# A change to a kernel

A Trainium2 kernel in Tile for eight cores. Each change is traced through the code before it is run; then its result is given, and at the end why.

## The inputs

From the reference program:

~~~python
D_MODEL = 1024
BATCH = 1
SEQ = 1024
DEPTH = 2
CHUNK = 64
N_A = max(1, DEPTH // 2)
N_B = DEPTH - N_A
GDN_HEADS = 8
GDN_HEAD_DIM = 128
GDN_WIDTH = GDN_HEADS * GDN_HEAD_DIM
CONV_WIDTH = 4
SB_HEADS = 16
SB_HEAD_DIM = 64
SB_WIDTH = SB_HEADS * SB_HEAD_DIM
Q_BLOCK = 128
EPS = 1e-6
kernel_name = "yoco_gdn_stickbreaking_trunk"
_drawn_inputs = setup_float32
def setup_float32(seed: int = 0) -> dict:
    key = jax.random.key(0)
    ks = jax.random.split(key, 24)
    D = D_MODEL
    nrm = lambda k, shape, s: jax.random.normal(k, shape, jnp.float32) * s
    dt = jnp.exp(jax.random.uniform(ks[8], (N_A, GDN_HEADS), minval=np.log(1e-3), maxval=np.log(1e-1)))
    return {
        "x": nrm(ks[0], (BATCH, SEQ, D), 1.0),
        "c": nrm(ks[1], (BATCH, D), 1.0),
        "norm_g": 1.0 + nrm(ks[2], (DEPTH, D), 0.02),
        "w_ada": nrm(ks[3], (DEPTH, D, 3 * D), 0.5 * D ** -0.5),
        "b_ada": nrm(ks[4], (DEPTH, 3 * D), 0.02),
        "w_in_a": nrm(ks[5], (N_A, D, 4 * GDN_WIDTH + 2 * GDN_HEADS), D ** -0.5),
        "conv_w_a": nrm(ks[6], (N_A, CONV_WIDTH, 3 * GDN_WIDTH), CONV_WIDTH ** -0.5),
        "a_log_a": jnp.log(jax.random.uniform(ks[7], (N_A, GDN_HEADS), minval=1.0, maxval=16.0)),
        "dt_bias_a": dt + jnp.log(-jnp.expm1(-dt)),
        "o_gain_a": 1.0 + nrm(ks[9], (N_A, GDN_HEAD_DIM), 0.02),
        "w_out_a": nrm(ks[10], (N_A, GDN_WIDTH, D), GDN_WIDTH ** -0.5),
        "kv_norm_g": 1.0 + nrm(ks[11], (D,), 0.02),
        "w_ada_kv": nrm(ks[12], (D, 2 * D), 0.5 * D ** -0.5),
        "b_ada_kv": nrm(ks[13], (2 * D,), 0.02),
        "w_kv": nrm(ks[14], (D, 2 * SB_WIDTH), D ** -0.5),
        "k_gain": 1.0 + nrm(ks[15], (SB_HEAD_DIM,), 0.02),
        "w_in_b": nrm(ks[16], (N_B, D, 2 * SB_WIDTH), D ** -0.5),
        "q_gain_b": 1.0 + nrm(ks[17], (N_B, SB_HEAD_DIM), 0.02),
        "w_out_b": nrm(ks[18], (N_B, SB_WIDTH, D), SB_WIDTH ** -0.5),
    }
def setup_float32(seed=0):
    import zlib
    import numpy as np
    out = dict(_drawn_inputs(seed))
    spreads = {}
    factors = {'norm_g': 7.725,
     'b_ada': 2.929,
     'o_gain_a': 8.0,
     'kv_norm_g': 8.0,
     'b_ada_kv': 8.0,
     'k_gain': 8.0,
     'q_gain_b': 8.0}
    for name, (base, spread) in spreads.items():
        noise = np.random.default_rng([zlib.crc32(name.encode()), seed]).standard_normal(out[name].shape)
        drawn = base * np.exp(spread * noise) if base else spread * noise
        out[name] = __import__('jax').numpy.asarray(drawn.astype(out[name].dtype))
    for name, factor in factors.items():
        out[name] = (out[name] * factor).astype(out[name].dtype)
    return out
def setup_inputs():
    return {k: jnp.asarray(v).astype(jnp.bfloat16) for k, v in setup_float32(0).items()}
~~~

## The kernel

This version passes the check below. Parts that the changes do not touch are left out, as marked.

~~~python
from concourse import mybir
import concourse.bass as bass
from concourse.libnrt import get_dma_mask_from_physical
from concourse.replica_groups import PhysicalAddress, logical_to_physical_core_id
ACT = mybir.ActivationFunctionType
OP = mybir.AluOpType
AX = mybir.AxisListType
ET_ = mybir.EngineType
BF = mybir.dt.bfloat16
HF = mybir.dt.float16
F32 = mybir.dt.float32
G8 = [list(range(8))]
AXES = ("core_a", "core_b", "hbm")
def input_shard_spec():
    return {
        "w_ada": (None, None, AXES),
        "w_ada_kv": (None, AXES),
        "a_log_a": (None, AXES),
        "dt_bias_a": (None, AXES),
    }
def kernel(tc, ins, outs):
    nc = tc.nc
    with tc.manual_schedule(engines={ET_.PE, ET_.SP, ET_.Pool, ET_.DVE, ET_.Activation}):
        body(tc, nc, ins, outs)
def phys_of(arm, rank):
    chip = arm.logical - arm.logical % 8
    return logical_to_physical_core_id(chip + rank, arm.node_id_4, trn_type="TRN2")
def to_root(arm, rank):
    return PhysicalAddress.from_phys(phys_of(arm, rank), node_id=arm.node_id_4)
def engines_of(arm, rank):
    return get_dma_mask_from_physical(int(arm) % 128, phys_of(arm, rank))
def arrivals(arm):
    here = phys_of(arm, 0)
    return sum(bin(get_dma_mask_from_physical(phys_of(arm, r), here)).count("1") for r in range(8))
def run_interleaved(main, fill, n=1):
    for _ in main:
        for _ in range(n):
            next(fill, None)
    for _ in fill:
        pass
def body(tc, nc, ins, outs):
    V, S, P, T, Y = nc.vector, nc.scalar, nc.gpsimd, nc.tensor, nc.sync
    out = outs[0]
    pools = {}
    def open_pool(name, **kw):
        cm = tc.sbuf_pool(name=name, **kw)
        pools[name] = cm
        return cm.__enter__()
    def close_pool(name):
        pools.pop(name).__exit__(None, None, None)
    sb = open_pool("sb", bufs=1)
    wk = open_pool("wk", bufs=2)
# ... lines 53 to 55 left out
    def bank(dt=F32, n=None):
        return pp.tile([128, n or (512 if dt == F32 else 1024)], dt, name="b", tag="b")
    def t_(shape, dt, name, tag=None, pool=None, at=None):
        if at is None:
            return (pool or sb).tile(shape, dt, name=name, tag=tag or name)
        return pa.tile(shape, dt, name=name, tag=tag or name, offset=at)
    def flat(ap):
        return ap.rearrange("p a b -> p (a b)")
    def after(ins_, dep, reason):
        tc.add_manual_dep(ins_.ins, dep.ins.name, mybir.DependencyInfo(mybir.DependencyClass.Sync, mybir.DependencyReason.DATA), reason=reason)
    O_X = 0
    O_H = O_X + 16384
    O_W = O_H + 16384
    O_A0 = O_W + 8256
    O_PRE = O_A0 + 6144
    O_ACT = O_PRE + 6336
    O_DG = O_ACT + 6144
    O_ET = O_DG + 3072
    O_M1 = O_ET + 4096
    O_STG = O_M1 + 10240
    O_G0 = O_STG + 6144
    O_TH = O_G0 + 2048
    x = ins["x"]
    def rows(ap):
        return ap.rearrange("(a b) -> a b", b=128)
    RC = t_([8, 128], BF, "RC", at=O_PRE + 4096)
    Y.dma_start(out=RC[:], in_=rows(ins["c"][0, :]))
# ... lines 83 to 92 left out
    def load_x(i):
        return Y.dma_start(out=xt[i][:], in_=x[0, 128 * i : 128 * i + 128, :])
    for i in range(4):
        load_x(i)
    zer = t_([128, 512], BF, "zer", at=O_PRE + 2048 * 3)
    V.memset(zer[:], 0.0)
    def warm(n, w=512, src=None):
        wb = bank()
        z = zer if src is None else src
        for _ in range(n):
            T.matmul(wb[:, 0:w], lhsT=z[:, 0:128], rhs=z[:, 0:w], start=True, stop=True)
# ... lines 104 to 109 left out
    P.affine_select(out=idn[:], in_=idn[:], pattern=[[-1, 128]], compare_op=OP.not_equal, fill=1.0, base=0, channel_multiplier=1)
# ... lines 111 to 116 left out
    U = t_([128, 128], BF, "U")
    P.affine_select(out=U[:], in_=ones[:], pattern=[[1, 128]], compare_op=OP.is_ge, fill=0.0, base=0, channel_multiplier=-1)
    NU = t_([128, 128], BF, "NU")
    P.tensor_scalar(NU[:], U[:], -1.0, None, OP.mult)
    SU = t_([128, 128], HF, "SU")
    P.affine_select(out=SU[:], in_=ones[:], pattern=[[1, 128]], compare_op=OP.is_ge, fill=0.0, base=-1, channel_multiplier=-1)
    z1 = wk.tile([128, 128], BF, name="dgt", tag="dgt", bufs=4)
    P.memset(z1[:], 0.0)
    mpos = t_([128, 128], BF, "mpos")
    P.affine_select(out=mpos[:], in_=z1[:], pattern=[[1, 128]], compare_op=OP.is_ge, fill=1e30, base=0, channel_multiplier=-1)
    mkeep = t_([128, 128], BF, "mkeep")
    P.affine_select(out=mkeep[:], in_=z1[:], pattern=[[-1, 128]], compare_op=OP.is_ge, fill=-1e9, base=-1, channel_multiplier=1)
    masks = {}
    def make_mask(b_):
        m = wk.tile([128, 64], HF, name="mw", tag="mw")
        n2 = 64 // b_
        P.memset(m[:], 1.0)
        mv = m[:].rearrange("p (g j) -> p g j", j=b_)
        P.affine_select(out=mv, in_=mv, pattern=[[-2 * b_, n2], [0, b_]], compare_op=OP.is_ge, fill=0.0, base=-b_, channel_multiplier=1)
        P.affine_select(out=mv, in_=mv, pattern=[[2 * b_, n2], [0, b_]], compare_op=OP.is_ge, fill=0.0, base=2 * b_ - 1, channel_multiplier=-1)
        m4 = t_([128, 256], HF, f"mm{b_}")
        P.tensor_copy(m4[:].rearrange("p (a b) -> p a b", a=4), m[:].unsqueeze(1).to_broadcast([128, 4, 64]))
        masks[b_] = m4
# ... lines 140 to 150 left out
    LV = (1, 2, 4, 8, 16, 32, 64)
# ... lines 152 to 157 left out
    dt32 = t_([128, 2], F32, "dt32")
    xs = [t_([128, 1024], HF, f"xs{i}", at=O_STG + 2048 * i if i < 3 else O_M1 + 2048 * (i - 3)) for i in range(8)]
    def rsqrt_(o, i_, scale):
        n = i_.shape[1]
        P.tensor_scalar(o, i_, scale, 1e-6, OP.mult, OP.add)
        P.tensor_tensor(o, o, mhalf[:, 0:n], OP.pow)
# ... lines 164 to 176 left out
    def behind(d, dep=None):
        after(d, trig0 if dep is None else dep, "behind a send")
    for i in range(4, 8):
        behind(load_x(i), rs_op)
# ... lines 181 to 183 left out
    RCW = t_([12, 128], BF, "RCW")
    cw = ins["conv_w_a"][0, :, :]
    for qi in (1, 0, 2):
        behind(Y.dma_start(out=RCW[4 * qi : 4 * qi + 4, :], in_=cw[:, bass.ds(pid * 128 + 1024 * qi, 128)]))
    dtf = t_([128, 2], BF, "sc2")
    behind(Y.dma_start(out=dtf[:, 0:1], in_=ins["a_log_a"][0:1, 0:1].to_broadcast([128, 1])))
# ... lines 190 to 200 left out
    rsx = mod0[:, :, 3]
    m0 = t_([128, 24], F32, "m0")
    sc0 = t_([128, 8], F32, "sc0")
    def scale_x(i, eng):
        if eng is S:
            S.activation(xs[i][:], xt[i][:], ACT.Copy, scale=mod0[:, i, 3:4])
            return
        eng.tensor_scalar(xs[i][:], xt[i][:], mod0[:, i, 3:4], None, OP.mult)
    for b_ in LV:
        make_mask(b_)
    scale_x(0, V)
    scale_x(1, S)
    scale_x(2, V)
    V.tensor_tensor(m0[:].rearrange("p (r j) -> p r j", j=3), mod0[:, :, 0:3], RT0[:, 0:24].rearrange("p (r j) -> p r j", j=3), OP.add)
    V.scalar_tensor_tensor(sc0[:], m0[:, 8:16], 1.0, RT0[:, 24:32], OP.add, OP.mult)
    scale_x(4, V)
    scale_x(3, S)
    hT = [[t_([128, 512], HF, f"hT{k}_{hh}", at=O_H + 8192 * hh + 1024 * k) for k in range(8)] for hh in range(2)]
    def trans_x(hh):
        bs = [bank(HF) for _ in range(4)]
        for i in range(4):
            for k in range(8):
                c0 = 512 * (k % 2) + 128 * i
                T.transpose(bs[k // 2][:, c0 : c0 + 128], xs[4 * hh + i][:, 128 * k : 128 * k + 128], idh[:])
            if hh == 0:
                warm(1)
        return bs
    def evac_x(hh, b, g, eng):
        for k in (2 * g, 2 * g + 1):
            src = b[:, 512 * (k % 2) : 512 * (k % 2) + 512]
            if eng is S:
                S.activation(hT[hh][k][:], src, ACT.Identity, scale=sc0[:, k : k + 1], bias=m0[:, k : k + 1])
            else:
                V.tensor_scalar(hT[hh][k][:], src, sc0[:, k : k + 1], m0[:, k : k + 1], OP.mult, OP.add)
    bx0 = trans_x(0)
    evac_x(0, bx0[0], 0, S)
# ... lines 237 to 245 left out
    RTC = t_([128, 12], F32, "RTC")
# ... lines 247 to 254 left out
    R = t_([64, 128], BF, "R")
# ... lines 256 to 268 left out
    dcv = [t_([128, 4, 128], HF, f"dcv{q}", at=O_DG + 1024 * q) for q in range(3)]
    def taps(q):
        for j in range(4):
            P.tensor_scalar(dcv[q][:, j, :], idn[:], RTC[:, 4 * q + j : 4 * q + j + 1], None, OP.mult)
    taps(1)
    gates = [t_([128, 1024], HF, "gate0", at=O_G0)]
    def gate_gen(gi, mm, eng):
        for hh in range(2):
            b = bank()
            for i in range(4):
                k = 4 * hh + i
                dgt = wk.tile([128, 128], HF, name="dgt", tag="dgt", bufs=4)
                eng.tensor_scalar(dgt[:], idn[:], mm[:, 16 + k : 17 + k], None, OP.mult)
                T.matmul(b[:, 128 * i : 128 * i + 128], lhsT=ones[:], rhs=dgt[:], start=True, stop=True)
            S.copy(gates[gi][:, 512 * hh : 512 * hh + 512], b[:])
            yield
    Xs, XTs = [], []
    for h in range(2):
        for nm, l in (("X", Xs), ("XT", XTs)):
            t = t_([128, 4, 128], HF, f"{nm}s{h}", at=O_X + 12288 + 2048 * (nm == "X") + 1024 * h)
            V.tensor_copy(t[:], idh[:].unsqueeze(1).to_broadcast([128, 4, 128]))
            l.append(t)
    pre = [[t_([128, 515], HF, f"pre{qi}_{hh}", at=O_PRE + 1056 * (3 * hh + qi)) for qi in range(3)] for hh in range(2)]
    act = [[t_([128, 512], HF, f"act{qi}_{hh}", at=O_ACT + 1024 * (3 * hh + qi)) for qi in range(3)] for hh in range(2)]
    for q in range(3):
        V.memset(pre[0][q][:, 0:3], 0.0)
    zs = t_([128, 8, 128], HF, "zs", at=O_A0 + 4096)
    zab = t_([128, 8, 2], F32, "zab")
    zbanks = {}
    def th_tile(n=512):
        return wk.tile([128, n], F32, name="th", tag="th")
    def zab_proj(hh):
        for i2 in range(2):
            b = bank()
            for i in range(2):
                c0 = 128 * (2 * i2 + i)
                for k in range(8):
                    T.matmul(b[:, 130 * i : 130 * i + 130], lhsT=hT[hh][k][:, c0 : c0 + 128], rhs=wz[:, k, :], start=(k == 0), stop=(k == 7))
            b3 = b[:, 0:260].rearrange("p (a c) -> p a c", c=130)
            t0 = 4 * hh + 2 * i2
            V.tensor_copy(zab[:, t0 : t0 + 2, :], b3[:, :, 128:130])
            zbanks[t0] = b3
    def zsilu(t0):
        b3 = zbanks.pop(t0)[:, :, 0:128]
        th = th_tile(256)
        t3 = th[:].rearrange("p (a c) -> p a c", a=2)
        S.activation(t3, b3, ACT.Tanh, scale=0.5)
        V.scalar_tensor_tensor(zs[:, t0 : t0 + 2, :], t3, 1.0, b3, OP.add, OP.mult)
    def proj(hh, qi, eng):
        b = bank()
        for k in range(8):
            T.matmul(b[:], lhsT=wq3[qi][:, k, :], rhs=hT[hh][k][:], start=(k == 0), stop=(k == 7))
            if k % 2 == 1:
                yield
        (S.copy if eng is S else V.tensor_copy)(pre[hh][qi][:, 3:515], b[:])
        if hh == 0:
            P.tensor_copy(pre[1][qi][:, 0:3], pre[0][qi][:, 512:515])
    def conv(hh, qi):
        b = bank()
        for j in range(4):
            T.matmul(b[:], lhsT=dcv[qi][:, j, :], rhs=pre[hh][qi][:, j : j + 512], start=(j == 0), stop=(j == 3))
            if j % 2 == 1:
                yield
        th = th_tile()
        S.activation(th[:], b[:], ACT.Tanh, scale=0.5)
        yield
        V.scalar_tensor_tensor(act[hh][qi][:], th[:], 1.0, b[:], OP.add, OP.mult)
    def run(g):
        for _ in g:
            pass
    beta = t_([128, 8], F32, "beta")
    ya = t_([128, 8], F32, "ya")
    zab_proj(0)
    zsilu(0)
    zsilu(2)
    run(proj(0, 1, S))
    gg = gate_gen(0, m0, P)
    zab_proj(1)
    S.activation(ya[:], zab[:, :, 1], ACT.Softplus, bias=dt32[:, 1:2])
    ghi = t_([128, 8], BF, "ghi")
    V.tensor_scalar(ghi[:], ya[:], ea[:, 0:1], None, OP.mult)
    glo = t_([128, 8], BF, "glo")
    V.scalar_tensor_tensor(glo[:], ya[:], ea[:, 0:1], ghi[:], OP.mult, OP.subtract)
    S.activation(beta[:], zab[:, :, 0], ACT.Tanh, scale=0.5)
    P.tensor_scalar(beta[:], beta[:], 0.5, 0.5, OP.mult, OP.add)
    k1 = proj(1, 1, V)
    run(k1)
    k0c = conv(0, 1)
    run(k0c)
    b = bank()
    T.matmul(b[:, 0:8], lhsT=U[:], rhs=ghi[:], start=True, stop=False)
    T.matmul(b[:, 0:8], lhsT=U[:], rhs=glo[:], start=False, stop=True)
    T.matmul(b[:, 8:16], lhsT=ones[:], rhs=ghi[:], start=True, stop=False)
    T.matmul(b[:, 8:16], lhsT=ones[:], rhs=glo[:], start=False, stop=True)
    eg2 = t_([128, 16], F32, "eg2")
    S.activation(eg2[:], b[:, 0:16], ACT.Exp, scale=-1.0)
    eg, egl = eg2[:, 0:8], eg2[:, 8:16]
    gc = t_([128, 8], F32, "gc")
    V.tensor_copy(gc[:], b[:, 0:8])
    kd0 = t_([128, 8], F32, "kd0")
    V.tensor_sub(kd0[:], gc[:], b[:, 8:16])
    S.activation(kd0[:], kd0[:], ACT.Exp)
    ET = [t_([128, 4, 128], HF, f"ET{h}", at=O_ET + 1024 * h) for h in range(2)]
    ETs = [t_([128, 4, 128], HF, f"ETs{h}", at=O_ET + 2048 + 1024 * h) for h in range(2)]
    def decay(h):
        b = bank()
        for i in range(4):
            n = 4 * h + i
            o = b[:, 128 * i : 128 * i + 128]
            hi, lo = ghi[:, n : n + 1].to_broadcast([128, 128]), glo[:, n : n + 1].to_broadcast([128, 128])
            T.matmul(o, lhsT=hi, rhs=U[:], start=True, stop=False)
            T.matmul(o, lhsT=lo, rhs=U[:], start=False, stop=False)
            T.matmul(o, lhsT=NU[:], rhs=hi, start=False, stop=False)
            T.matmul(o, lhsT=NU[:], rhs=lo, start=False, stop=False)
            T.matmul(o, lhsT=idn[:], rhs=mpos[:], start=False, stop=True)
        S.activation(flat(ET[h][:]), b[:], ACT.Exp, scale=-1.0)
        V.tensor_tensor(ETs[h][:], ET[h][:], SU[:].unsqueeze(1).to_broadcast([128, 4, 128]), OP.mult)
    decay(0)
    next(gg, None)
    next(gg, None)
    next(gg, None)
    taps(0)
    taps(2)
    k1c = conv(1, 1)
    run(k1c)
    ss = t_([128, 16], F32, "ss")
    nb2 = t_([128, 8], F32, "nb2")
    rk = t_([128, 8], F32, "rk")
    ik = t_([128, 8], F32, "ik")
    brk = t_([128, 8], F32, "brk")
    nbrk = t_([128, 8], F32, "nbrk")
    kd = t_([128, 8], F32, "kd")
    HT = {}
    for j, nm in enumerate(("NT", "ke", "kdec", "Qd", "attT", "dM")):
        HT[nm] = [t_([128, 4, 128], HF, f"{nm}{h}", at=O_X + 2048 * j + 1024 * h) for h in range(2)]
    HT["vb"] = [t_([128, 4, 128], HF, f"vb{h}", at=O_A0 + 1024 * h) for h in range(2)]
    for j, nm in enumerate(("u", "wn", "MT", "QT", "og")):
        HT[nm] = [t_([128, 4, 128], HF, f"{nm}{h}", at=O_H + 2048 * j + 1024 * h) for h in range(2)]
    Sb = [t_([128, 128], HF, f"Sb{n}", at=O_A0 + 2048 + 256 * n) for n in range(8)]
    ogT = t_([128, 8, 128], HF, "ogT", at=O_PRE)
    so = t_([128, 8], F32, "so")
    e2 = t_([128, 8], F32, "e2")
    fr = t_([128, 8], F32, "fr")
    RT = t_([128, 64], F32, "RT")
    def bc(ap, n=4):
        return ap.unsqueeze(2).to_broadcast([128, n, 128])
    def v4(b):
        return b[:, 0:512].rearrange("p (a b) -> p a b", a=4)
    def sumsq(h, qi, eng):
        a_ = act[h][qi]
        sq = wk.tile([128, 512], HF, name="sq", tag="sq")
        eng.tensor_tensor(sq[:], a_[:], a_[:], OP.mult)
        b = bank(n=8)
        for i in range(4):
            T.matmul(b[:, i : i + 1], lhsT=sq[:, 128 * i : 128 * i + 128], rhs=ones[:, 0:1], start=True, stop=True)
        o = 8 * (qi == 0) + 4 * h
        V.tensor_scalar(ss[:, o : o + 4], b[:, 0:4], 4e-6, None, OP.add)
    def gram(h):
        c4 = slice(4 * h, 4 * h + 4)
        ak = act[h][1]
        b = bank()
        for i in range(4):
            T.matmul(b[:, 128 * i : 128 * i + 128], lhsT=ak[:, 128 * i : 128 * i + 128], rhs=ak[:, 128 * i : 128 * i + 128], start=True, stop=True)
        sumsq(h, 1, V)
        V.reciprocal(nb2[:, c4], ss[:, c4])
        V.scalar_tensor_tensor(nb2[:, c4], nb2[:, c4], -1.0, beta[:, c4], OP.mult, OP.mult)
        for i in range(4):
            V.scalar_tensor_tensor(HT["NT"][h][:, i, :], b[:, 128 * i : 128 * i + 128], nb2[:, 4 * h + i : 4 * h + i + 1], ETs[h][:, i, :], OP.mult, OP.mult)
        P.tensor_tensor(rk[:, c4], ss[:, c4], mhalf[:, 0:4], OP.pow)
        P.tensor_tensor(ik[:, c4], ss[:, c4], rk[:, c4], OP.mult)
        P.tensor_scalar(ik[:, c4], ik[:, c4], 0.5, None, OP.mult)
        P.tensor_tensor(brk[:, c4], beta[:, c4], rk[:, c4], OP.mult)
        P.tensor_scalar(nbrk[:, c4], brk[:, c4], -1.0, None, OP.mult)
        P.tensor_tensor(kd[:, c4], kd0[:, c4], rk[:, c4], OP.mult)
    def trans4(a_):
        b = bank(HF, n=512)
        for i in range(4):
            T.transpose(b[:, 128 * i : 128 * i + 128], a_[:, 128 * i : 128 * i + 128], idh[:])
        return v4(b)
    def scale4(dst, src, sc, h):
        for i in range(4):
            S.activation(dst[:, i, :], src[:, i, :], ACT.Copy, scale=sc[:, 4 * h + i : 4 * h + i + 1])
    def prep_k(h):
        c4 = slice(4 * h, 4 * h + 4)
        bk = trans4(act[h][1])
        yield
        scale4(HT["ke"][h], bk, eg, h)
        V.tensor_tensor(HT["kdec"][h][:], bk, bc(kd[:, c4]), OP.mult)
        for i in range(4):
            P.tensor_scalar(HT["dM"][h][:, i, :], idh[:], egl[:, 4 * h + i : 4 * h + i + 1], None, OP.mult)
        yield
    def prep_v(h):
        c4 = slice(4 * h, 4 * h + 4)
        bv = trans4(act[h][2])
        yield
        V.tensor_tensor(HT["vb"][h][:], bv, bc(ik[:, c4]), OP.mult)
    def prep_q(h):
        c4 = slice(4 * h, 4 * h + 4)
        aq, ak, av = act[h]
        b = bank()
        for i in range(4):
            T.matmul(b[:, 128 * i : 128 * i + 128], lhsT=ak[:, 128 * i : 128 * i + 128], rhs=aq[:, 128 * i : 128 * i + 128], start=True, stop=True)
        yield
        for i in range(4):
            V.scalar_tensor_tensor(HT["attT"][h][:, i, :], b[:, 128 * i : 128 * i + 128], rk[:, 4 * h + i : 4 * h + i + 1], ET[h][:, i, :], OP.mult, OP.mult)
        bq = trans4(aq)
        yield
        scale4(HT["Qd"][h], bq, eg, h)
        yield
        sumsq(h, 0, V)
        V.tensor_scalar(e2[:, c4], ss[:, 8 + 4 * h : 12 + 4 * h], 4.0 * 128 * 1e-6, None, OP.mult)
    def cols(t, lb, par):
        return t.rearrange("p a (g h j) -> p (a g) h j", h=2, j=lb)[:, :, par, :]
    def cols1(t, lb, par):
        return t.rearrange("p (g h j) -> p g h j", h=2, j=lb)[:, :, par, :]
    def solve_level(h, l):
        lb = LV[l]
        NT, X, XT = HT["NT"][h], Xs[h], XTs[h]
        b = bank(n=256)
        for i in range(4):
            T.matmul(b[:, 64 * i : 64 * i + 64], lhsT=NT[:, i, :], rhs=cols1(X[:, i, :], lb, 0), start=True, stop=True)
        Yt = Ys[h]
        V.tensor_tensor(cols(Yt[:], lb, 0), b[:].rearrange("p (g j) -> p g j", j=lb), masks[lb][:].rearrange("p (g j) -> p g j", j=lb), OP.mult)
        yield
        b2 = bank(n=256)
        for i in range(4):
            T.matmul(b2[:, 64 * i : 64 * i + 64], lhsT=Yt[:, i, :], rhs=cols1(XT[:, i, :], lb, 1), start=True, stop=True)
        if lb < 64:
            b3 = bank(n=256)
            for i in range(4):
                o = b3[:, 64 * i : 64 * i + 64]
                T.matmul(o, lhsT=idh[:], rhs=cols1(X[:, i, :], lb, 0), start=True, stop=False)
                T.matmul(o, lhsT=XT[:, i, :], rhs=cols1(Yt[:, i, :], lb, 0), start=False, stop=True)
        xo_ = cols(XT[:], lb, 1)
        V.scalar_tensor_tensor(xo_, b2[:].rearrange("p (g j) -> p g j", j=lb), ev[:, l : l + 1], xo_, OP.mult, OP.add)
        if lb < 64:
            S.copy(cols(X[:], lb, 0), b3[:].rearrange("p (g j) -> p g j", j=lb))
        yield
    def post(h):
        c4 = slice(4 * h, 4 * h + 4)
        XT = XTs[h]
        ke, vb, kdec, Qd, attT, dM = (HT[n][h] for n in ("ke", "vb", "kdec", "Qd", "attT", "dM"))
        u, wn, MT, QT = (HT[n][h] for n in ("u", "wn", "MT", "QT"))
        b = bank()
        for i in range(4):
            T.matmul(b[:, 128 * i : 128 * i + 128], lhsT=XT[:, i, :], rhs=ke[:, i, :], start=True, stop=True)
        V.tensor_tensor(wn[:], v4(b), bc(nbrk[:, c4]), OP.mult)
        b = bank()
        for i in range(4):
            T.matmul(b[:, 128 * i : 128 * i + 128], lhsT=XT[:, i, :], rhs=vb[:, i, :], start=True, stop=True)
        scale4(u, v4(b), brk, h)
        yield
        b = bank()
        for i in range(4):
            o = b[:, 128 * i : 128 * i + 128]
            T.matmul(o, lhsT=idh[:], rhs=dM[:, i, :], start=True, stop=False)
            T.matmul(o, lhsT=wn[:, i, :], rhs=kdec[:, i, :], start=False, stop=True)
        V.tensor_copy(flat(MT[:]), b[:])
        b = bank()
        for i in range(4):
            o = b[:, 128 * i : 128 * i + 128]
            T.matmul(o, lhsT=Qd[:, i, :], rhs=idh[:], start=True, stop=False)
            T.matmul(o, lhsT=wn[:, i, :], rhs=attT[:, i, :], start=False, stop=True)
        S.copy(flat(QT[:]), b[:])
        yield
    obs = {}
    def out_block(n):
        h, i = n // 4, n % 4
        attT, u, QT = (HT[nm][h] for nm in ("attT", "u", "QT"))
        ob = bank(n=128)
        T.matmul(ob[:], lhsT=attT[:, i, :], rhs=u[:, i, :], start=True, stop=(n == 0))
        if n > 0:
            T.matmul(ob[:], lhsT=QT[:, i, :], rhs=Sb[n][:], start=False, stop=True)
        j = wk.tile([128, 128], BF, name="jo", tag="jo")
        S.activation(j[:], ob[:], ACT.Square, scale=(4.0 / 128) ** 0.5, accum_out=so[:, n : n + 1])
        obs[n] = ob
    def out_scale(n):
        c2 = slice(n - 1, n + 1)
        P.tensor_tensor(fr[:, c2], so[:, c2], e2[:, c2], OP.add)
        P.tensor_tensor(fr[:, c2], fr[:, c2], mhalf[:, 0:2], OP.pow)
    def out_gate(n):
        for m in (n - 1, n):
            V.scalar_tensor_tensor(HT["og"][m // 4][:, m % 4, :], obs.pop(m)[:], fr[:, m : m + 1], zs[:, m, :], OP.mult, OP.mult)
    def out_trans(n):
        tb = bank(HF, n=256)
        for j, m in enumerate((n - 1, n)):
            T.transpose(tb[:, 128 * j : 128 * j + 128], HT["og"][m // 4][:, m % 4, :], idh[:])
        S.activation(flat(ogT[:, n - 1 : n + 1, :]), tb[:], ACT.Copy, scale=RT[:, 58:59])
    def scan():
        for n in range(8):
            h, i = n // 4, n % 4
            kdec, u, MT = (HT[nm][h] for nm in ("kdec", "u", "MT"))
            if n < 7:
                b = bank(n=128)
                T.matmul(b[:], lhsT=kdec[:, i, :], rhs=u[:, i, :], start=True, stop=(n == 0))
                if n > 0:
                    T.matmul(b[:], lhsT=MT[:, i, :], rhs=Sb[n][:], start=False, stop=True)
                V.tensor_copy(Sb[n + 1][:], b[:])
            out_block(n)
            if n % 2 == 1:
                out_scale(n)
            if n >= 3 and n % 2 == 1:
                out_gate(n - 2)
            if n >= 4 and n % 2 == 0:
                out_trans(n - 3)
            yield
        out_gate(7)
        out_trans(5)
        out_trans(7)
    def params_T():
        rp1 = bank(BF)
        T.transpose(rp1[:, 0:64], R[:], idn[0:64, 0:64])
        V.tensor_copy(RT[:], rp1[:, 0:64])
        yield
    mp1 = []
    def mod1_gen():
        mp = bank()
        for w, n, o in ((wada1, 3, 0), (wadk, 2, 3)):
            for j in range(n):
                for k in range(8):
                    T.matmul(mp[:, o + j : o + j + 1], lhsT=w[:, k, 128 * j : 128 * j + 128], rhs=ca[:, k : k + 1], start=(k == 0), stop=(k == 7))
                yield
        mod1s = t_([128, 8], F32, "mod1s")
        P.memset(mod1s[:], 0.0)
        V.tensor_scalar(mod1s[:, 0:5], mp[:, 0:5], 0.5, None, OP.mult)
        mod1 = t_([128, 8, 8], F32, "mod1")
        with tc.collective(replica_groups=G8, shared_outs=[mod1[:]], sems=1) as cc:
            (r,) = cc.sems
            cc.remote_dma_broadcast_einops(mod1[:], mod1s[:], remote_sem=r, repeat="R p f -> S p R f")
            cc.wait_inc(r, 16, acquire=[mod1[:]])
        mp1.extend([mod1])
        yield
    def mod1_use():
        mod1 = mp1[0]
        m1 = t_([128, 24], F32, "m1")
        P.tensor_tensor(m1[:].rearrange("p (r j) -> p r j", j=3), mod1[:, :, 0:3], RT[:, 0:24].rearrange("p (r j) -> p r j", j=3), OP.add)
        mk = t_([128, 16], F32, "mk")
        P.tensor_tensor(mk[:].rearrange("p (r j) -> p r j", j=2), mod1[:, :, 3:5], RT[:, 24:40].rearrange("p (r j) -> p r j", j=2), OP.add)
        sc1 = t_([128, 8], F32, "sc1")
        P.tensor_scalar(sc1[:], m1[:, 8:16], 1.0, None, OP.add)
        P.tensor_tensor(sc1[:], sc1[:], RT[:, 40:48], OP.mult)
        sck = t_([128, 8], F32, "sck")
        P.tensor_scalar(sck[:], mk[:, 8:16], 1.0, None, OP.add)
        P.tensor_tensor(sck[:], sck[:], RT[:, 48:56], OP.mult)
        kqg = t_([128, 1], F32, "kqg")
        P.tensor_scalar(kqg[:], RT[:, 56:57], 0.125, None, OP.mult)
        P.tensor_tensor(kqg[:], kqg[:], RT[:, 57:58], OP.mult)
        return m1, mk, sc1, sck, kqg
    woap = t_([128, 8, 1024], HF, "woap")
    wkv = t_([128, 8, 2048], BF, "wkv")
    winb = t_([128, 8, 2048], BF, "winb")
    def bulk_loads():
        big = [(wkv, ins["w_kv"][:, :], j) for j in (0, 1)] + [(winb, ins["w_in_b"][0, :, :], j) for j in (0, 1)]
        big += [(wkv, ins["w_kv"][:, :], j) for j in (2, 3)] + [(winb, ins["w_in_b"][0, :, :], j) for j in (2, 3)]
        for k in range(8):
            wst = t_([128, 1024], BF, f"woa{k}", at=O_STG + 2048 * (k % 3))
            behind(Y.dma_start(out=wst[:], in_=ins["w_out_a"][0, 128 * k : 128 * k + 128, :]))
            (V if k % 3 == 2 else P).tensor_tensor(woap[:, k, :], wst[:], gates[0][:], OP.mult)
            if k >= 2:
                load_big(*big.pop(0))
            yield
        for w in big:
            load_big(*w)
    def load_big(w, src, j):
        for k in range(0, 8, 2):
            behind(Y.dma_start(out=w[:, k : k + 2, 512 * j : 512 * j + 512], in_=src.rearrange("(k p) c -> p k c", p=128)[:, k : k + 2, 512 * j : 512 * j + 512]))
    decay(1)
    gram(0)
    gram(1)
    def solver(h):
        for l in range(7):
            yield from solve_level(h, l)
    def fill_v():
        yield from proj(0, 2, S)
        yield from proj(1, 2, S)
        yield from conv(0, 2)
        yield from conv(1, 2)
        yield from prep_v(0)
        yield from prep_v(1)
        yield from params_T()
        yield from mod1_gen()
    def fill_q():
        yield from prep_k(0)
        yield from proj(0, 0, S)
        yield from prep_k(1)
        yield from proj(1, 0, S)
        yield from conv(0, 0)
        yield from conv(1, 0)
        yield from prep_q(0)
        yield from prep_q(1)
    def z_gen():
        zsilu(4)
        yield
        zsilu(6)
        yield
    def both(*gens):
        gens = list(gens)
        while gens:
            for g_ in list(gens):
                try:
                    next(g_)
                except StopIteration:
                    gens.remove(g_)
                    continue
                yield
    f = both(fill_v(), fill_q(), z_gen())
    sv = [solver(0), solver(1)]
    bl = bulk_loads()
    for st_ in range(14):
        for h in range(2):
            next(sv[h], None)
            next(f, None)
            if st_ % 2 == 1:
                next(f, None)
        if st_ % 2 == 0:
            next(bl, None)
    run(sv[0])
    run(sv[1])
    run(f)
    run(bl)
    wob = t_([128, 8, 128], BF, "wob")
    behind(Y.dma_start(out=wob[:], in_=ins["w_out_b"][0, :, :].rearrange("(k p) c -> p k c", p=128)[:, :, bass.ds(pid * 128, 128)]))
    wobp = t_([128, 8, 128], HF, "wobp")
    m1, mk, sc1, sck, kqg = mod1_use()
    gsel = t_([128, 1], F32, "gsel")
    Y.dma_start(out=gsel[:], in_=m1[:, bass.ds(pid + 16, 1)])
    def gate1_gen():
        for _ in range(4):
            yield
        dgt = wk.tile([128, 128], HF, name="dgt", tag="dgt", bufs=4)
        V.tensor_scalar(dgt[:], idn[:], gsel[:, 0:1], None, OP.mult)
        b = bank(n=128)
        T.matmul(b[:], lhsT=ones[:], rhs=dgt[:], start=True, stop=True)
        yield
        g1 = wk.tile([128, 128], HF, name="dgt", tag="dgt", bufs=4)
        S.copy(g1[:], b[:])
        yield
        V.tensor_tensor(wobp[:], wob[:], g1[:].unsqueeze(1).to_broadcast([128, 8, 128]), OP.mult)
    run(post(0))
    run(post(1))
    run_interleaved(scan(), gate1_gen())
    ogA = t_([128, 8, 128], HF, "ogA", at=O_PRE + 2048)
    def a2a(dst, src):
        with tc.collective(replica_groups=G8, shared_outs=[dst[:]], sems=1) as cc:
            (r,) = cc.sems
            cc.remote_dma_broadcast_einops(dst[:], src[:], remote_sem=r, rearrange="R p S f -> S p R f")
            cc.wait_inc(r, 16, acquire=[dst[:]])
        return cc.last_trigger
    a2a(ogA, ogT)
    eps = t_([128, 1], F32, "eps")
    V.memset(eps[:], 1e-6)
    hb2 = t_([128, 2], BF, "hb2")
    V.memset(hb2[:], 0.0)
    V.memset(hb2[0:64, 0:1], 1.0)
    V.memset(hb2[64:128, 1:2], 1.0)
    tiny = t_([128, 1], F32, "tiny")
    S.activation(tiny[:], eps[:], ACT.Sqrt)
    warm(6, src=xown)
    def rsqrt_act(o, i_, scale):
        S.activation(o, i_, ACT.Sqrt, scale=scale, bias=eps[:, 0:1])
        V.reciprocal(o, o)
    x1 = t_([128, 1024], F32, "x1")
    x1h = t_([128, 1024], HF, "xn", at=O_PRE + 4096)
    ss1 = t_([128, 2], F32, "ss1")
    yb = []
    for hh in range(2):
        sl = slice(512 * hh, 512 * hh + 512)
        b = bank()
        T.matmul(b[:], lhsT=idn[:], rhs=xown[:, sl], start=True, stop=False)
        for k in range(8):
            T.matmul(b[:], lhsT=ogA[:, k, :], rhs=woap[:, k, sl], start=False, stop=(k == 7))
        j = wk.tile([128, 512], BF, name="j5", tag="th")
        S.activation(j[:], b[:], ACT.Square, accum_out=ss1[:, hh : hh + 1])
        V.tensor_copy(x1h[:, sl], b[:])
        if hh == 0:
            S.copy(x1[:, sl], b[:])
        yb.append(b)
    rs1 = t_([128, 1], F32, "rs1")
    V.tensor_add(rs1[:], ss1[:, 0:1], ss1[:, 1:2])
    rsqrt_act(rs1[:], rs1[:], 1.0 / 1024)
    dg1 = t_([128, 128], HF, "dg1")
    V.tensor_scalar(dg1[:], idh[:], rs1[:, 0:1], None, OP.mult)
    warm(4, src=xown)
    xb = [bank(), bank()]
    for k in range(8):
        T.matmul(xb[k // 4][:, 128 * (k % 4) : 128 * (k % 4) + 128], lhsT=x1h[:, 128 * k : 128 * k + 128], rhs=dg1[:], start=True, stop=True)
    hk = [t_([128, 128], HF, f"hk{k}", tag=f"mm{LV[k]}" if k < 7 else "Y0") for k in range(8)]
    hq = [t_([128, 128], HF, f"hq{k}") for k in range(8)]
    def modulate(o, k, sc, sh, eng):
        src = xb[k // 4][:, 128 * (k % 4) : 128 * (k % 4) + 128]
        if eng is S:
            S.activation(o[:], src, ACT.Identity, scale=sc[:, k : k + 1], bias=sh[:, k : k + 1])
        else:
            V.tensor_scalar(o[:], src, sc[:, k : k + 1], sh[:, k : k + 1], OP.mult, OP.add)
    KO = (0, 4, 1, 5, 2, 6, 3, 7)
    for k in KO:
        modulate(hk[k], k, sck, mk, V if k < 4 else S)
    for k in KO:
        modulate(hq[k], k, sc1, m1, V if k < 4 else S)
    V.tensor_copy(x1[:, 512:1024], yb[1][:])
    close_pool("pa")
    pb = open_pool("pb", bufs=1, reuse_waits="tile")
    kTs, kTa, vs, va, zTs, zTa = (t_([128, 8, 128], HF, n, pool=pb) for n in ("kTs", "kTa", "vs", "va", "zTs", "zTa"))
    x1c = t_([128, 8, 128], F32, "x1c", pool=pb)
    qTs, qTa = (t_([128, 8, 130], HF, n, pool=pb) for n in ("qTs", "qTa"))
# ... lines 774 to 777 left out
    def send(j, dst, src):
        cc.remote_dma_broadcast_einops(dst[:], src[:], remote_sem=cc.sems[j], rearrange="R p S f -> S p R f")
        cc.wait_inc(cc.sems[j], 16, acquire=[dst[:]])
    def proj_t(h, w, c0, mid=None):
        b = bank()
        for k in KO:
            T.matmul(b[:], lhsT=h[k][:], rhs=w[:, k, c0 : c0 + 512], start=(k == KO[0]), stop=(k == KO[-1]))
            if k == KO[3] and mid is not None:
                mid()
        return b
    def proj_f(h, w, c0):
        b = bank()
        for i in range(4):
            for k in range(8):
                T.matmul(b[:, 128 * i : 128 * i + 128], lhsT=w[:, k, c0 + 128 * i : c0 + 128 * i + 128], rhs=h[k][:], start=(k == 0), stop=(k == 7))
        return b
    def norm_k(b, hh):
        b3 = b[:].rearrange("p (a d) -> p a d", d=64)
        s2 = pb.tile([128, 8, 64], F32, name="s2", tag="s2", bufs=2)
        S.activation(s2[:], b3, ACT.Square)
        rsh = wk.tile([128, 8], F32, name="rsh", tag="rsh")
        V.reduce_sum(rsh[:], s2[:], AX.X)
        rsqrt_act(rsh[:], rsh[:], 1.0 / 64)
        V.tensor_tensor(nk[hh][:].rearrange("p (a d) -> p a d", d=64), b3, rsh[:].unsqueeze(2).to_broadcast([128, 8, 64]), OP.mult)
    def trans_k(hh):
        tb = bank(HF, n=512)
        for i in range(4):
            T.transpose(tb[:, 128 * i : 128 * i + 128], nk[hh][:, 128 * i : 128 * i + 128], idh[:])
        S.activation(flat(kTs[:, 4 * hh : 4 * hh + 4, :]), tb[:], ACT.Copy, scale=kqg[:, 0:1])
    sqs = [pb.tile([128, 512], BF, name="sqq", tag="sqq", bufs=2) for _ in range(2)]
    rqb = bank(n=16)
    def square_q(b, hh):
        S.activation(sqs[hh][:], b[:], ACT.Square)
        V.tensor_copy(qTs[:, 4 * hh : 4 * hh + 4, 0:128], b[:].rearrange("p (a t) -> p a t", t=128))
    def sum_q(hh):
        for i in range(4):
            j = 4 * hh + i
            T.matmul(rqb[:, 2 * j : 2 * j + 2], lhsT=sqs[hh][:, 128 * i : 128 * i + 128], rhs=hb2[:], start=True, stop=True)
# ... lines 816 to 828 left out
    rq = wk.tile([128, 16], F32, name="rq", tag="rq")
# ... lines 830 to 839 left out
    def proj_z(hh):
        b = proj_f(hq, winb, 1024 + 512 * hh)
        sg = pb.tile([128, 512], F32, name="sg", tag="sg", bufs=2)
        S.activation(sg[:], b[:], ACT.Sigmoid)
        V.tensor_tensor(flat(zTs[:, 4 * hh : 4 * hh + 4, :]), b[:], sg[:], OP.mult)
# ... lines 845 to 850 left out
    def att_logits(i, h):
        n = 128 * (i + 1)
        hp = slice(64 * h, 64 * h + 64)
        keep = pb.tile([128, 1024], F32, name="keep", tag="keep", bufs=4)
        for c0 in range(0, n, 512):
            cw_ = min(512, n - c0)
            b = bank()
            last = c0 + cw_ == n
            T.matmul(b[:, 0:cw_], lhsT=qTa[hp, i, 0:128], rhs=kflat[hp, c0 : c0 + cw_], start=True, stop=not last)
            if last:
                T.matmul(b[:, cw_ - 128 : cw_], lhsT=idn[:], rhs=mkeep[:], start=False, stop=True)
            S.activation(keep[:, c0 : c0 + cw_], b[:, 0:cw_], ACT.Sigmoid, scale=rqn[:, i, h : h + 1])
        A = As[cnt[0] % 3]
# ... lines 864 to 866 left out
        w = pb.tile([128, 1024], HF, name="w", tag="w", bufs=3)
        P.tensor_tensor(w[:, 0:n], A[:, 1025 - n : 1025], A[:, 1024 - n : 1024], OP.subtract)
        return w
    def att_trans(i, h, w):
        n = 128 * (i + 1)
        tb = bank(HF)
        for s in range(i + 1):
            T.transpose(tb[:, 128 * s : 128 * s + 128], w[:, 128 * s : 128 * s + 128], idh[:])
        wT = pb.tile([128, 1024], HF, name="wT", tag="wT", bufs=3)
        S.copy(wT[:, 0:n], tb[:, 0:n])
        return wT
    oTs = {}
    def att_out(i, h, wT):
        hp = slice(64 * h, 64 * h + 64)
        if h == 0:
            oTs[i] = bank(n=128)
        oT = oTs[i]
        for s in range(i + 1):
            T.matmul(oT[hp, :], lhsT=va[:, s, hp], rhs=wT[:, 128 * s : 128 * s + 128], start=(s == 0), stop=(s == i))
    def att_gate(i):
        j, a = where[i]
        V.tensor_tensor(os_[j][:, a, :], oTs.pop(i)[:], zTa[:, i, :], OP.mult)
    order = (0, 2, 7, 6, 5, 4, 3, 1)
    pieces = (order[0:3], order[3:5], order[5:7], order[7:8])
    np_ = len(pieces)
    od = [pb.tile([128, 8, 128 * len(p)], HF, name=f"oall{j}", tag=f"oall{j}") for j, p in enumerate(pieces)]
    xd = [t_([128, len(p), 8, 128], BF, f"xall{j}", tag=("wkv", "winb", "woap", "xown")[j]) for j, p in enumerate(pieces)]
    os_ = [pb.tile([128, len(p), 128], HF, name=f"o2{j}", tag=f"o2{j}") for j, p in enumerate(pieces)]
    xs_ = [pb.tile([128, len(p), 128], BF, name=f"xo{j}", tag=f"xo{j}") for j, p in enumerate(pieces)]
# ... lines 896 to 898 left out
    def gather(j):
        cc = ccr[0]
        cc.remote_dma_broadcast_einops(od[j][:], os_[j][:].rearrange("p a t -> p (a t)"), remote_sem=cc.sems[j], repeat="R p f -> S p R f")
        cc.wait_inc(cc.sems[j], 16, acquire=[od[j][:]])
    def columns(j):
        p = pieces[j]
        for a0 in range(0, len(p), 4):
# ... lines 906 to 912 left out
            a = 0
            while a < len(q):
                n = 1
                while a + n < len(q) and q[a + n] == q[a] - n:
                    n += 1
                V.tensor_tensor(xs_[j][:, a0 + a : a0 + a + n, :], b3[:, a : a + n, :], x1c[:, q[a] - n + 1 : q[a] + 1, :][:, ::-1, :], OP.add)
                a += n
    def to_rank0(js):
        cc = ccr[0]
        for arm in tc.SwitchCoreId([ET_.Pool], n=512):
            me = arm.logical % 8
            root = to_root(arm, 0)
            for j in js:
                for a in range(len(pieces[j])):
                    cc.remote_dma(xd[j][:, a, me, :], xs_[j][:, a, :], remote_sem=cc.sems[np_ + j], pid=root.pnc, routing_id=root.rid, dma_engine_mask=engines_of(arm, 0))
            if me == 0:
                for j in js:
                    cc.wait_inc(cc.sems[np_ + j], len(pieces[j]) * arrivals(arm), acquire=[xd[j][:]])
    units = [(i, h) for i in order for h in range(2)]
    ws, wts = {}, {}
    for step in range(len(units) + 4):
# ... lines 934 to 942 left out
        if 0 <= step - 3 < len(units):
            wts[step - 3] = att_trans(*units[step - 3], ws.pop(step - 3))
        if 0 <= step - 4 < len(units):
            att_out(*units[step - 4], wts.pop(step - 4))
        if step in (9, 10):
            att_gate(order[step - 9])
        if step >= 9 and step % 2 == 1:
            att_gate(units[step - 4][0])
        if step == 10:
# ... lines 952 to 973 left out
~~~

## The check

Each version is built for the chip and then run in the instruction-level simulator with its race detector on. The run must end, and the outputs must be finite and agree with the reference within bounds. A version can fail by a data race, a semaphore race, a deadlock, NaN or inf, wrong values, a read of memory that it has not written, or a refusal by the build. The simulator fills memory that was never written with NaN and refuses most reads of bytes that still belong to an earlier tile. Tile gives a tile its slot at its first write; tiles of one tag take their slots in the order in which the code first writes them, while other ready work may be reordered; a deadlock over slots is found when the kernel is built.

## Change 1, to the kernel above

~~~diff
--- before.py
+++ after.py
@@ -342,7 +342,7 @@
     zsilu(0)
     zsilu(2)
     run(proj(0, 1, S))
-    gg = gate_gen(0, m0, P)
+    gg = gate_gen(0, m0, V)
     zab_proj(1)
     S.activation(ya[:], zab[:, :, 1], ACT.Softplus, bias=dt32[:, 1:2])
     ghi = t_([128, 8], BF, "ghi")
@@ -384,13 +384,20 @@
         S.activation(flat(ET[h][:]), b[:], ACT.Exp, scale=-1.0)
         V.tensor_tensor(ETs[h][:], ET[h][:], SU[:].unsqueeze(1).to_broadcast([128, 4, 128]), OP.mult)
     decay(0)
+    taps(2)
+    taps(0)
+    fv_ = [proj(hh, q, S) for q in (2, 0) for hh in range(2)]
+    def fill_proj(n):
+        for _ in range(n):
+            while fv_ and next(fv_[0], StopIteration) is StopIteration:
+                fv_.pop(0)
+            if not fv_:
+                return
+    next(gg, None)
+    run(conv(1, 1))
     next(gg, None)
     next(gg, None)
-    next(gg, None)
-    taps(0)
-    taps(2)
-    k1c = conv(1, 1)
-    run(k1c)
+    fill_proj(2)
     ss = t_([128, 16], F32, "ss")
     nb2 = t_([128, 8], F32, "nb2")
     rk = t_([128, 8], F32, "rk")
@@ -414,22 +421,28 @@
         return ap.unsqueeze(2).to_broadcast([128, n, 128])
     def v4(b):
         return b[:, 0:512].rearrange("p (a b) -> p a b", a=4)
-    def sumsq(h, qi, eng):
+    def square(h, qi):
         a_ = act[h][qi]
         sq = wk.tile([128, 512], HF, name="sq", tag="sq")
-        eng.tensor_tensor(sq[:], a_[:], a_[:], OP.mult)
+        V.tensor_tensor(sq[:], a_[:], a_[:], OP.mult)
+        return sq
+    def sum_sq(h, qi, sq):
         b = bank(n=8)
         for i in range(4):
             T.matmul(b[:, i : i + 1], lhsT=sq[:, 128 * i : 128 * i + 128], rhs=ones[:, 0:1], start=True, stop=True)
         o = 8 * (qi == 0) + 4 * h
         V.tensor_scalar(ss[:, o : o + 4], b[:, 0:4], 4e-6, None, OP.add)
-    def gram(h):
+    gb = {}
+    def gram_mm(h):
+        ak = act[h][1]
+        b = gb[h] = bank()
+        for i in range(4):
+            T.matmul(b[:, 128 * i : 128 * i + 128], lhsT=ak[:, 128 * i : 128 * i + 128], rhs=ak[:, 128 * i : 128 * i + 128], start=True, stop=True)
+        return square(h, 1)
+    def gram(h, sq):
         c4 = slice(4 * h, 4 * h + 4)
-        ak = act[h][1]
-        b = bank()
-        for i in range(4):
-            T.matmul(b[:, 128 * i : 128 * i + 128], lhsT=ak[:, 128 * i : 128 * i + 128], rhs=ak[:, 128 * i : 128 * i + 128], start=True, stop=True)
-        sumsq(h, 1, V)
+        b = gb.pop(h)
+        sum_sq(h, 1, sq)
         V.reciprocal(nb2[:, c4], ss[:, c4])
         V.scalar_tensor_tensor(nb2[:, c4], nb2[:, c4], -1.0, beta[:, c4], OP.mult, OP.mult)
         for i in range(4):
@@ -453,7 +466,7 @@
         bk = trans4(act[h][1])
         yield
         scale4(HT["ke"][h], bk, eg, h)
-        V.tensor_tensor(HT["kdec"][h][:], bk, bc(kd[:, c4]), OP.mult)
+        scale4(HT["kdec"][h], bk, kd, h)
         for i in range(4):
             P.tensor_scalar(HT["dM"][h][:, i, :], idh[:], egl[:, 4 * h + i : 4 * h + i + 1], None, OP.mult)
         yield
@@ -461,7 +474,7 @@
         c4 = slice(4 * h, 4 * h + 4)
         bv = trans4(act[h][2])
         yield
-        V.tensor_tensor(HT["vb"][h][:], bv, bc(ik[:, c4]), OP.mult)
+        scale4(HT["vb"][h], bv, ik, h)
     def prep_q(h):
         c4 = slice(4 * h, 4 * h + 4)
         aq, ak, av = act[h]
@@ -475,7 +488,11 @@
         yield
         scale4(HT["Qd"][h], bq, eg, h)
         yield
-        sumsq(h, 0, V)
+    def sum_q_sq(h):
+        c4 = slice(4 * h, 4 * h + 4)
+        sq = square(h, 0)
+        yield
+        sum_sq(h, 0, sq)
         V.tensor_scalar(e2[:, c4], ss[:, 8 + 4 * h : 12 + 4 * h], 4.0 * 128 * 1e-6, None, OP.mult)
     def cols(t, lb, par):
         return t.rearrange("p a (g h j) -> p (a g) h j", h=2, j=lb)[:, :, par, :]
@@ -623,7 +640,7 @@
         for k in range(8):
             wst = t_([128, 1024], BF, f"woa{k}", at=O_STG + 2048 * (k % 3))
             behind(Y.dma_start(out=wst[:], in_=ins["w_out_a"][0, 128 * k : 128 * k + 128, :]))
-            (V if k % 3 == 2 else P).tensor_tensor(woap[:, k, :], wst[:], gates[0][:], OP.mult)
+            P.tensor_tensor(woap[:, k, :], wst[:], gates[0][:], OP.mult)
             if k >= 2:
                 load_big(*big.pop(0))
             yield
@@ -632,15 +649,18 @@
     def load_big(w, src, j):
         for k in range(0, 8, 2):
             behind(Y.dma_start(out=w[:, k : k + 2, 512 * j : 512 * j + 512], in_=src.rearrange("(k p) c -> p k c", p=128)[:, k : k + 2, 512 * j : 512 * j + 512]))
+    sq0 = gram_mm(0)
     decay(1)
-    gram(0)
-    gram(1)
+    fill_proj(2)
+    sq1 = gram_mm(1)
+    gram(0, sq0)
+    fill_proj(3)
+    gram(1, sq1)
+    fill_proj(4)
     def solver(h):
         for l in range(7):
             yield from solve_level(h, l)
     def fill_v():
-        yield from proj(0, 2, S)
-        yield from proj(1, 2, S)
         yield from conv(0, 2)
         yield from conv(1, 2)
         yield from prep_v(0)
@@ -649,9 +669,7 @@
         yield from mod1_gen()
     def fill_q():
         yield from prep_k(0)
-        yield from proj(0, 0, S)
         yield from prep_k(1)
-        yield from proj(1, 0, S)
         yield from conv(0, 0)
         yield from conv(1, 0)
         yield from prep_q(0)
@@ -671,7 +689,14 @@
                     gens.remove(g_)
                     continue
                 yield
-    f = both(fill_v(), fill_q(), z_gen())
+    def rest_proj():
+        while fv_:
+            fill_proj(1)
+            yield
+    def chain(*gens):
+        for g_ in gens:
+            yield from g_
+    f = chain(rest_proj(), both(fill_v(), fill_q(), z_gen()))
     sv = [solver(0), solver(1)]
     bl = bulk_loads()
     for st_ in range(14):
@@ -705,8 +730,13 @@
         yield
         V.tensor_tensor(wobp[:], wob[:], g1[:].unsqueeze(1).to_broadcast([128, 8, 128]), OP.mult)
     run(post(0))
-    run(post(1))
-    run_interleaved(scan(), gate1_gen())
+    sc_ = scan()
+    sq_ = both(sum_q_sq(0), sum_q_sq(1))
+    for _ in post(1):
+        next(sc_)
+        next(sq_, None)
+    run(sq_)
+    run_interleaved(sc_, gate1_gen())
     ogA = t_([128, 8, 128], HF, "ogA", at=O_PRE + 2048)
     def a2a(dst, src):
         with tc.collective(replica_groups=G8, shared_outs=[dst[:]], sems=1) as cc:
~~~

### Trace

1. The hunks, in order.
 - `gate_gen(0, m0, P)` becomes `V`: the four `dgt` slots, m0, idn.
 - After `decay(0)`: taps(2) and taps(0) move up, `fv_` holds four proj generators, `fill_proj` advances them, and conv(1,1) moves between gate steps. Touches dcv, pre and banks of tag "b".
 - sumsq splits into `square` (tag "sq") and `sum_sq` (bank, ss). gram splits into `gram_mm` (bank kept in gb) and `gram`.
 - prep_k and prep_v: kdec and vb are scaled on ScalarE by scale4.
 - prep_q loses sumsq and the e2 write; the new `sum_q_sq` holds them.
 - bulk_loads: woap products all on GpSimd.
 - gram, decay and fill_proj calls are reordered; proj leaves fill_v and fill_q; `f` becomes a chain.
 - post(1) is interleaved with scan and sum_q_sq.

2. Gate on VectorE. `eng.tensor_scalar(dgt[:], idn[:], mm[:, 16 + k : 17 + k], None, OP.mult)` has SBUF operands and an F32 [128,1] scalar, as gate1_gen already uses on V. Can V wait on a slot that only a later instruction frees? The first trip fills four slots, each read by its own PE matmul; the second trip's dgt needs the matmul of four tiles earlier, already queued on PE. The third `next(gg, None)` only ends the generator. Closed.

3. Taps. `P.tensor_scalar(dcv[q][:, j, :], ...)` reads RTC, which taps(1) already read. dcv[2] and dcv[0] are first read by conv(0,2) and conv(0,0) inside f, long afterwards. Where RTC is filled is left out, but its earlier use by taps(1) needs columns 4:8 only; columns 0:4 and 8:12 were read at nearly this same point before. No new early read of consequence shows.

4. fill_proj by hand. proj yields four times (k = 1, 3, 5, 7), and the copy follows the fourth.
 - fill_proj(2): proj(0,2), yields 1 and 2. The next fill_proj(2): yields 3 and 4.
 - fill_proj(3): the copy to pre[0][2] and P's copy of its tail into pre[1][2], exhaustion, pop; proj(1,2) yields 1, 2, 3.
 - fill_proj(4): yield 4; copy, pop and proj(0,0) yield 1; then 2 and 3.
 - rest_proj: yield 4; copy, pop and proj(1,0) yield 1; 2; 3; 4; then copy, pop, empty list, return.
 Each proj(0,q) ends before proj(1,q) starts, so the three-column tail is written before conv(1,q). `chain` runs rest_proj before both(...), so conv reads complete pre tiles. Closed by `yield from g_`.

5. Banks. How many does the tag hold? The pool line is left out. zbanks[4] and zbanks[6] stay live until z_gen. At the fullest point there are those two, gb[0], the partial proj, decay(1)'s bank or gb[1], and sum_sq's bank: about six. PSUM has eight banks. Their readers (S for proj, V for gram, S for z) do not need a later bank to progress. No cycle is shown; the exact count rests on the omitted line.

6. Tag "sq", in wk with bufs=2. sq0 and sq1 live together: two slots. The later sum_q_sq pair also takes two, after sum_sq has consumed the first two. Both fit.

7. gram order. `sq0 = gram_mm(0)` reads act[0][1] from conv(0,1); gram_mm(1) reads act[1][1] from conv(1,1), which has run. gram(1, sq1) reads ETs[1], written by decay(1) before it. kd and ik are written on P inside gram, before f starts. Closed by those calls preceding `f =`.

8. scale4 into kdec and vb. `S.activation(dst[:, i, :], src[:, i, :], ACT.Copy, scale=sc[...])` reads HF PSUM and writes HF SBUF, the form ke uses. The Trainium skill's PSUM page lets ScalarE read PSUM of any dtype at element alignment. kd and ik are F32 [128,8] tiles, sliced to one column. Legal.

9. woap on GpSimd: wst, gates[0] and woap are all SBUF, so the ban on PSUM for GpSimd is not touched. The wst overlays are as before.

10. e2. It was written in prep_q, which run(f) finished before scan. Its only writer is now in sum_q_sq: `V.tensor_scalar(e2[:, c4], ss[:, 8 + 4 * h : 12 + 4 * h], ...)`, placed after that generator's `yield`. Its reader is out_scale: `P.tensor_tensor(fr[:, c2], so[:, c2], e2[:, c2], OP.add)`. Does the write still come first?
 - `for _ in post(1)` makes two trips, since post yields twice.
 - Trip 1: post(1) makes wn and u of half 1. `next(sc_)` runs n = 0: Sb[1], out_block(0), yield; no out_scale since 0 % 2 is 0. `next(sq_, None)` enters both, which calls next on sum_q_sq(0): square(0, 0), yield.
 - Trip 2: post(1) makes MT and QT of half 1. `next(sc_)` runs n = 1: Sb[2], out_block(1), and, as n % 2 == 1, `out_scale(1)`, which reads e2[:, 0:2]. Only then does `next(sq_, None)` run square(1, 0).
 - After the loop, `run(sq_)` resumes sum_q_sq(0) and reaches sum_sq and e2[:, 0:4], then half 1 and e2[:, 4:8].
 So the read of e2[:, 0:2] is traced before any write of e2.

11. Could another line fill e2 earlier? `e2 = t_([128, 8], F32, "e2")` allocates in sb with its own tag and no memset. The printed code between that line and scan contains no other write of e2, and no lines are left out there. Could dependency tracking put the later write first? Tile derives order from access history as traced, so the V write that follows becomes a write after the P read, not its source. The skill's rule on semaphores adds nothing: no producer precedes the read. Columns 2:8 are read by out_scale(3), (5) and (7), which follow run(sq_), so only columns 0:2 are hit.

12. Other data of the interleaved scan. n = 0 and n = 1 read kdec, u, MT, QT and attT of half 0, all finished by post(0). so columns 0 and 1 are written by out_block(0) and (1) before out_scale(1). Half-1 data is first read at n = 4, after post(1). Sound apart from e2.

13. Weighing. Steps 2 to 9 and 12 show no fault in the printed lines. Step 10 is certain on every schedule: out_scale(1) consumes two columns of a tile that has had no write, and the tile gets its slot only at its first write. The expected first report is a read of unwritten memory. The NaN that would travel through fr and og into the output is a consequence, and a complaint from the builder about a tile with no slot is a less likely form of the same fault.

Verdict before the run: it reads memory that it has not written, or goes out of bounds (chance of passing: 3 in 100).

### Result

The version read memory that it had not written, or went out of bounds.

~~~text
concourse.bass_interp.WorkerFailure: Worker process crashed during simulation: 1 (exit code 1), 3 (exit code 1), 4 (exit code 1), 5 (exit code 1), 6 (exit code 1), 7 (exit code 1)
Worker 1 raised RuntimeError: Attempt to read data for sbuf tensor e2_740 (id: 177) accessed memory that's uninitialized
(The other workers' errors are in this exception's `raised`, and on stderr.)
~~~

## Trying a fix

Step 10 found this fault: the message's uninitialized `e2_740` is tile `e2`, read by `out_scale(1)` before `sum_q_sq(0)` writes columns 0:4. Six workers crashed; worker 1's text is printed. A repair advances `sq_` ahead of `sc_`, three steps before scan's n = 1, keeping the interleaving.

~~~diff
--- before.py
+++ after.py
@@ -733,7 +733,8 @@
     sc_ = scan()
     sq_ = both(sum_q_sq(0), sum_q_sq(1))
+    next(sq_)
     for _ in post(1):
+        next(sq_, None)
         next(sc_)
-        next(sq_, None)
     run(sq_)
     run_interleaved(sc_, gate1_gen())
~~~

The first step squares half 0 and trip 1 squares half 1. Trip 2 resumes both generators to their ends, so all eight columns of `e2` are written before `out_scale(1)`. Two `sq` tiles still fit two slots, and each `sum_sq` bank is read at once beside only `obs[0]`. The build already passed with nearly this order. What remains is a hidden value or race fault later in the scan, which seems unlikely. Chance of passing: 90 in 100.

The patched version passed the check.

The run confirms that the three `sq_` steps placed before scan's n = 1 cure the fault in the simulator; the patched version was not run on a chip. The rest of the change is kept, and `sq_` is still stepped around the parts of `post(1)`. In the traced order both squares move ahead of scan's n = 0, the first of them ahead of `post(1)` too, and both `sum_sq` calls with the writes of `e2` move from after the loop to ahead of n = 1. `run(sq_)` then finds nothing left to do.

## Why change 1 failed

The check decides the case: here it refuses GpSimd's read of bytes of `e2` that nothing has written, and a write traced after a read cannot be that read's source. Before the change `prep_q` wrote `e2` inside `f`, and `run(f)` ended before `scan()` was stepped.

A chip would be harmed too: as traced, `fr[:, 0:2]` would be formed from leftover SBUF bytes and scale the first two blocks wrongly (not run).

The trace in hindsight. The forecast was right. Step 10 decided it, by running the two trips of `post(1)` by hand; step 11 closed the escape that another line fills `e2`. One sentence of step 5 is false: it says that the readers of the live banks need no later bank, but in `gram` the bank from `gb` is read together with `nb2`, which waits for the bank that `sum_sq` takes afterwards. The verdict did not rest on it; steps 10 and 11 hold. Recounted: `fill_proj` calls of 2, 2, 3 and 4 leave proj(0,0) after its third yield. The result settles the doubt in step 13: the report is a refused read, not a NaN in an output nor a build refusal over a slot. Step 3 rested on the left-out fill of `RTC`, and step 5 on the left-out pool line; the patched version keeps both regions and passes, which removes these doubts for the simulator.

To carry over. When a producer moves into a generator that is stepped beside its consumer, count the steps on both sides up to the consumer's first read, and check that the write does not sit behind a later `yield` or a final drain.
